# A change to a kernel

A Trainium2 kernel in Tile. Each change is traced through the code before it is run; then its result is given, and at the end why.

## The inputs

From the reference program:

~~~python
D_MODEL = 1024
BATCH = 1
SEQ = 2048
DEPTH = 1
CHUNK = 64
HEAD_DIM = 64
N_HEADS_SB = 4
N_HEADS_CH = 8
CONV_CH = 256
CONV_WIDTH = 3
N_PREV_CHUNKS = 8
BAND = (N_PREV_CHUNKS + 1) * CHUNK
REL_CLIP = 128
Q_BLOCK = 128
D_SB = N_HEADS_SB * HEAD_DIM
D_CH = N_HEADS_CH * HEAD_DIM
D_MIX = D_SB + D_CH + CONV_CH
D_IN = 3 * D_SB + 3 * D_CH + 3 * CONV_CH
N_OUT_GROUPS = D_MIX // HEAD_DIM
D_FF = ((8 * D_MODEL // 3 + 255) // 256) * 256
EPS = 1e-6
kernel_name = "hybrid_stickbreak_chunkattn_shortconv_block"
_drawn_inputs = setup_inputs
def setup_inputs(seed: int = 0) -> dict:
    key = jax.random.key(seed)
    ks = jax.random.split(key, 14)
    f32 = jnp.float32
    def gain(k, n):
        return 1.0 + 0.02 * jax.random.normal(k, (DEPTH, n), f32)
    return {
        "x": jax.random.normal(ks[0], (BATCH, SEQ, D_MODEL), f32),
        "attn_norm_w": gain(ks[1], D_MODEL),
        "w_in": jax.random.normal(ks[2], (DEPTH, D_MODEL, D_IN), f32) * D_MODEL ** -0.5,
        "q_norm_w": gain(ks[3], HEAD_DIM),
        "k_norm_w": gain(ks[4], HEAD_DIM),
        "rel_bias": 0.1 * jax.random.normal(ks[5], (DEPTH, N_HEADS_CH, 2 * REL_CLIP + 1), f32),
        "conv_w": jax.random.normal(ks[6], (DEPTH, CONV_WIDTH, CONV_CH), f32) * CONV_WIDTH ** -0.5,
        "out_norm_w": gain(ks[7], D_MIX),
        "w_out": jax.random.normal(ks[8], (DEPTH, D_MIX, D_MODEL), f32) * D_MIX ** -0.5,
        "ffn_norm_w": gain(ks[9], D_MODEL),
        "w_gate": jax.random.normal(ks[10], (DEPTH, D_MODEL, D_FF), f32) * D_MODEL ** -0.5,
        "w_up": jax.random.normal(ks[11], (DEPTH, D_MODEL, D_FF), f32) * D_MODEL ** -0.5,
        "w_down": jax.random.normal(ks[12], (DEPTH, D_FF, D_MODEL), f32) * D_FF ** -0.5,
    }
def setup_inputs(seed=0):
    import zlib
    import numpy as np
    out = dict(_drawn_inputs(seed))
    spreads = {}
    factors = {'q_norm_w': 4.525,
     'k_norm_w': 5.723,
     'out_norm_w': 3.726,
     'ffn_norm_w': 5.106,
     'rel_bias': 3.528}
    for name, (base, spread) in spreads.items():
        noise = np.random.default_rng([zlib.crc32(name.encode()), seed]).standard_normal(out[name].shape)
        drawn = base * np.exp(spread * noise) if base else spread * noise
        out[name] = __import__('jax').numpy.asarray(drawn.astype(out[name].dtype))
    for name, factor in factors.items():
        out[name] = (out[name] * factor).astype(out[name].dtype)
    return out
~~~

## The kernel

This version passes the check below. Parts that the changes do not touch are left out, as marked.

~~~python
from contextlib import ExitStack
from itertools import chain, islice
import concourse.bass as bass
import concourse.tile as tile
from concourse import mybir
from concourse._compat import with_exitstack
from concourse.masks import make_identity
F32 = mybir.dt.float32
F32R = mybir.dt.float32r
F16 = mybir.dt.float16
BF16 = mybir.dt.bfloat16
I32 = mybir.dt.int32
# ... lines 13 to 15 left out
D = 1024
# ... lines 17 to 23 left out
GRP = 512
CW = 640
def run_all(steps):
    for _ in steps:
        pass
def f32(ap):
    return ap.bitcast(F32)
@with_exitstack
def trunk(ctx: ExitStack, tc: tile.TileContext, x, anw, w_in, qnw, knw, biasx, conv_w, onw, w_out,
          fnw, w_gate, w_up, w_down, out):
    nc = tc.nc
    NTOK = x.shape[0]
    NB = NTOK // 128
    NG = NTOK // GRP
    DFF = w_gate.shape[1]
    NF = DFF // 128
    HALVES = [list(range(NG - 1, NG // 2 - 1, -1)), list(range(NG // 2 - 1, -1, -1))]
# ... lines 41 to 45 left out
    consts = ctx.enter_context(tc.tile_pool(name="consts", bufs=1))
    hp = ctx.enter_context(tc.tile_pool(name="hp", bufs=1))
    wp = ctx.enter_context(tc.tile_pool(name="wp", bufs=4))
    xp = ctx.enter_context(tc.tile_pool(name="xp", bufs=4))
# ... lines 50 to 86 left out
    def bank(name, bufs, cols=512):
        ring = Bank.rings.setdefault(name, [])
        if len(ring) == bufs:
            old = ring.pop(0)
            while not old.done:
                old.force() if old.force is not None else advance(old.piece)
        ring.append(Bank())
        return ps.tile([128, cols], F32, name=name, tag=name, bufs=bufs), ring[-1]
    def acc():
        return bank("acc", 2)
    def sc1():
        return bank("sc", 3)
    def tpb():
        return bank("tp", 2)
    def advance(p):
        before, running[0] = running[0], p
# ... lines 103 to 109 left out
    line = []
# ... lines 111 to 159 left out
    DS = {}
    INV = {}
    def descale(key, i):
        ds, one = DS[key]
        return ds[:, 0:1] if one else ds[:, i:i + 1]
    class Weights:
# ... lines 166 to 170 left out
        def load(self, n):
            if n >= len(self.plan) or n in self.raw or n in self.ready or self.plan[n] in wd:
                return
            shape, one, gain, srcs = block(self.plan[n])
            tiles = []
            for unit in srcs:
                raw = wp.tile([128, D], F32, name="wr", tag="wr", bufs=4)
# ... lines 178 to 182 left out
        def split(self, n):
# ... lines 184 to 186 left out
            if key in wd and n not in self.raw:
                made = []
                for t in wd[key]:
                    w = wp.tile([128, 2, D], F16, name="w16", tag="w16")
# ... lines 191 to 195 left out
            shape, one, gain, srcs = block(key)
# ... lines 197 to 205 left out
            o, bk = tpb()
# ... lines 207 to 219 left out
            ds = consts.tile([128, 2], F32, name=f"ds{len(DS)}")
# ... lines 221 to 227 left out
                w = wp.tile([128, 2, D], F16, name="w16", tag="w16")
# ... lines 229 to 233 left out
        def start(self, n, after=0.0):
# ... lines 235 to 256 left out
    def load_down(f):
        raw = wp.tile([128, D], F32, name="wr", tag="wr", bufs=4)
        nc.sync.dma_start(raw, w_down[f * 128:(f + 1) * 128, :])
        hi = fp.tile([128, D], F32R, name="wh", tag="dw", bufs=4)
        nc.scalar.copy(hi, raw)
        lo = fp.tile([128, D], F32R, name="wl", tag="dw", bufs=4)
        nc.vector.tensor_tensor(lo, raw, f32(hi), ALU.subtract)
        return hi, lo
# ... lines 265 to 267 left out
    def to_T(xn, hh, hl, t):
        cs = slice(t * 128, (t + 1) * 128)
        for i in range(2):
            p, bk = sc1() if stream.paced else tpb()
# ... lines 272 to 275 left out
            def parts(pk=p.rearrange("p (k c) -> p k c", k=4), ks=ks):
                nc.scalar.copy(hh[:, ks, cs], pk)
                nc.vector.tensor_tensor(hl[:, ks, cs], pk, hh[:, ks, cs], ALU.subtract)
            parts = bk.read(parts)
# ... lines 280 to 282 left out
    def gain_row(key):
        w = {"a": anw, "o": onw, "f": fnw}[key]
        gt = xp.tile([128, D], F32, name="gain", tag="gain", bufs=1)
        nc.sync.dma_start(gt, bass.AP(tensor=w.tensor, offset=w.offset, ap=[[0, 128], [1, D]]))
        if key not in GS:
# ... lines 288 to 293 left out
            nc.vector.tensor_scalar(t, t, -1.0, float(2 * 127 + (7 if key == "f" else 9)), op0=ALU.mult, op1=ALU.add)
# ... lines 295 to 300 left out
    def junk():
        return xp.tile([128, D], BF16, name="junk", tag="junk", bufs=1)
    def rms_rows(tiles, gain):
        a = small(2, "sa")
        for i, xt in enumerate(tiles):
            nc.scalar.activation(junk(), xt, AF.Square, accum_out=a[:, i:i + 1])
        yield 0.0
        nc.vector.tensor_scalar(a, a, -0.5 / D, -0.5 * EPS, op0=ALU.mult, op1=ALU.add)
        r = rsqrt(a, 2, "rr")
        for i, xt in enumerate(tiles):
            nc.vector.scalar_tensor_tensor(xt, xt, r[:, i:i + 1], gain, op0=ALU.mult, op1=ALU.mult)
# ... lines 312 to 320 left out
    kd, qd = [{(p, i, j): dp.tile([128, HT], F16, name=f"{n}d{p}_{i}{j}")
               for p in range(6) for i in range(2) for j in range(2)} for n in "kq"]
    vd = {(h, i): dp.tile([128, HT // 128, 4, 2, HD], F16, name=f"vd{h}_{i}")
          for h in range(0, 12, 4) for i in range(2)}
    def where(g):
        return (0, (g - NG // 2) * GRP) if g >= NG // 2 else (1, g * GRP)
    def late_consts():
        for i, w in enumerate((qnw, knw)):
# ... lines 329 to 333 left out
        for i, w in enumerate((qnw, knw)):
# ... lines 335 to 342 left out
        nc.vector.tensor_scalar(t, t, -1.0, float(2 * 127 + 9), op0=ALU.mult, op1=ALU.add)
# ... lines 344 to 350 left out
    class Rows:
        def __init__(self, H, groups, fetch, norm=None):
            self.H, self.fetch, self.norm = H, fetch, norm
            self.todo = [(g, t) for g in groups for t in (0, 2)]
            self.made = set()
            self.got = {}
            self.patient = False
        def get(self, g, t):
            if (g, t) not in self.got:
                self.got[g, t] = [self.fetch(g, b) for b in (t, t + 1)]
            return self.got[g, t]
        def ahead(self):
            if self.todo:
                g, t = self.todo.pop(0)
                if t == 0:
                    self.H[g] = hcols(g)
# ... lines 367 to 369 left out
                if self.norm is not None:
                    yield from self.norm(tiles)
                for b, xt in zip((t, t + 1), tiles):
                    yield from to_T(xt, *self.H[g], b)
                del self.got[g, t]
                self.made.add((g, t))
        def need(self, g, t):
            while (g, t) not in self.made:
                yield from self.ahead()
        def beside(self, steps):
            more = iter(()) if self.patient else self.ahead()
            self.patient = False
            for i, c in enumerate(steps):
                yield c
                if i % 4 == 3:
                    yield from islice(more, 1)
            yield from more
    def normed(key):
        gain = []
        def norm(tiles):
            if not gain:
                gain.append(gain_row(key))
            yield from rms_rows(tiles, gain[0])
        return norm
    def x_rows(H, groups):
        def fetch(g, b):
            xt = xp.tile([128, D], F32, name="xt", tag="xt")
# ... lines 397 to 399 left out
        return Rows(H, groups, fetch, normed("a"))
    def y_rows(H, groups):
        def fetch(g, b):
            yt = xp.tile([128, D], F32, name="yt", tag="xt")
            nc.sync.dma_start(yt, ynd[g * 4 + b])
            return yt
        return Rows(H, groups, fetch)
    def behind(what):
        if stream.paced:
            later(0.8, what)
        else:
            what()
    def proj_T(H, groups, u, use, between=None):
        wh, wl = u
        for g in groups:
            hh, hl = H[g]
            if between is not None and g == groups[-1]:
                yield from between()
            o, bk = acc()
            yield from mm3(o, lambda k: wh[:, k, :], lambda k: wl[:, k, :], lambda k: hh[:, k, :],
                           lambda k: hl[:, k, :], KT)
            behind(bk.read(lambda g=g, o=o: use(g, o)))
    def proj_N(H, groups, units, use, prep=None):
        for g in groups:
            hh, hl = H.get(g, (None, None))
            for t in range(0, 4, 2):
# ... lines 426 to 432 stand in the diff
                        lambda k: units[k // 4][1][:, k % 4], KT, 0.33)
                    for s, cs in ((s, slice((t + s) * 128, (t + s + 1) * 128)) for s in range(2)))
                yield from prep.beside(steps) if prep is not None else steps
                behind(bk.read(lambda g=g, t=t, o=o: use(g, t, o)))
    def put_parts(src, pair, g, d, scale):
        half, c = where(g)
        st = ap.tile([128, 2, 520], F16, name="st", tag="w2")[:, :, :GRP]
        nc.scalar.activation(st[:, 0, :], src, AF.Copy, scale=scale)
        nc.vector.scalar_tensor_tensor(st[:, 1, :], src, scale, st[:, 0, :], op0=ALU.mult, op1=ALU.subtract)
        for part in range(2):
            nc.sync.dma_start(d[pair, half, part][:, c:c + GRP], st[:, part, :])
    def v_block(H, groups, W, c0, head0, prep=None):
        units = W.get(("v", c0))
        if head0 not in VS:
            vs = consts.tile([128, 1], F32, name=f"vs{head0}")
# ... lines 448 to 450 left out
        def use(g, t, o):
            st = ap.tile([128, 2, 4, 2, HD], F16, name="vst", tag="vst")
            ov = o.rearrange("p (n d) -> p n d", d=HD)
            sv = st.rearrange("p b h a d -> p (b h) a d")
            nc.scalar.activation(sv[:, :, 0, :], ov, AF.Copy, scale=DOWN)
            nc.vector.scalar_tensor_tensor(sv[:, :, 1, :], ov, DOWN, sv[:, :, 0, :],
                                           op0=ALU.mult, op1=ALU.subtract)
# ... lines 458 to 460 left out
        yield from proj_N(H, groups, units, use, prep)
    def stick_qk(H, groups, W, pair):
        key = ("qk", pair)
        u = W.get(key)
# ... lines 465 to 471 left out
        for i, d in enumerate((kd, qd)):
            yield from proj_T(H, groups, u[i], lambda g, o, i=i, d=d: put_parts(o, pair, g, d, DOWN))
    def chunk_qk(H, groups, W, pair):
        units = W.get(("cqk", pair))
        qk = {}
        qa = []
        def use(g, t, o):
            s = ap.tile([128, 512], F32, name="qk", tag="w2")
            nc.scalar.activation(s, o, AF.Copy, scale=descale(("cqk", pair), 0))
            sq = ap.tile([128, 520], F32, name="qs", tag="w2")
            nc.gpsimd.tensor_tensor(sq[:, :512], s, s, ALU.mult)
            if t == 0:
                qa.append(small(16, "qa"))
# ... lines 485 to 488 left out
            if t == 2:
                nc.vector.tensor_scalar(a, a, -0.5 / HD, -0.5 * EPS, op0=ALU.mult, op1=ALU.add)
# ... lines 491 to 497 left out
        def finish(g, w, both):
            tp, bk = tpb()
            for b in range(4):
                src = both[b // 2 * 2][:, (b % 2) * 256 + w * 128:(b % 2) * 256 + w * 128 + 128]
                nc.tensor.transpose(tp[:, b * 128:(b + 1) * 128], src, ident)
            put_parts(tp, 2 + pair, g, (qd, kd)[w], nw[:, w:w + 1])
            bk.done = True
        yield from proj_N(H, groups, units, use)
    def conv_block(H, groups, W, b, between=None):
        HC = {}
        GB = {}
        def use_gc(g, o):
            gc = ap.tile([128, 520], F32, name="gc", tag="w2")
            nc.scalar.activation(gc[:, :512], o, AF.Copy, scale=descale(("cx", b), 0))
            HC[g] = gc
        def use_xc(g, o):
# ... lines 514 to 518 left out
            t1 = ap.tile([128, 520], F32, name="t1", tag="w2")
            nc.vector.tensor_scalar(t1[:, :512], hc[:, 0:512], cw[:, b, 2:3], None, op0=ALU.mult)
            nc.vector.scalar_tensor_tensor(t1[:, :512], hc[:, 1:513], cw[:, b, 1:2], t1[:, :512],
                                           op0=ALU.mult, op1=ALU.add)
            nc.vector.scalar_tensor_tensor(t1[:, :512], hc[:, 2:514], cw[:, b, 0:1], t1[:, :512],
                                           op0=ALU.mult, op1=ALU.add)
            GB[g] = t1
        def use_gb(g, o):
            t1 = GB[g]
            nc.vector.scalar_tensor_tensor(t1[:, :512], o, descale(("cb", b), 0), t1[:, :512],
                                           op0=ALU.mult, op1=ALU.mult)
            later(3.0, lambda: finish(g, t1))
        def finish(g, t1):
            tp, bk = tpb()
            for i in range(4):
                nc.tensor.transpose(tp[:, i * 128:(i + 1) * 128], t1[:, i * 128:(i + 1) * 128], ident)
            yc = ap.tile([128, 520], F32, name="yc", tag="w2")
            nc.scalar.copy(yc[:, :512], tp)
            bk.done = True
            for i in range(4):
                nc.sync.dma_start(ydr[g * 4 + i][:, 768 + 128 * b:896 + 128 * b], yc[:, i * 128:(i + 1) * 128])
        u = W.get(("cx", b))
        yield from proj_T(H, groups, u[0], use_gc)
        yield from proj_T(H, groups, u[1], use_xc)
        yield from proj_T(H, groups, W.get(("cb", b))[0], use_gb, between)
    def turned(src, n):
        wh = ap.tile([128, CW], F16, name="wth", tag="wth")
        wl = ap.tile([128, CW], F16, name="wtl", tag="wtl")
        parts = [(0, 3), (3, 5)] if n == 5 else [(0, n)]
        tps = []
        for b0, b1 in parts:
            tps.append(tpb())
# ... lines 551 to 554 left out
        for (tp, bk), (b0, b1) in zip(tps, parts):
            nc.scalar.activation(wh[:, b0 * 128:b1 * 128], tp[:, :(b1 - b0) * 128], AF.Copy, scale=WSC)
        yield
        for (tp, bk), (b0, b1) in zip(tps, parts):
            bk.done = True
            s = slice(b0 * 128, b1 * 128)
            nc.vector.scalar_tensor_tensor(wl[:, s], tp[:, :(b1 - b0) * 128], WSC, wh[:, s], op0=ALU.mult,
                                           op1=ALU.subtract)
        return wh, wl
    def weighted(av, wh, wl, vs, first, last):
        n = len(vs)
        def high(i):
            nc.tensor.matmul(av, wh[:, i * 128:(i + 1) * 128], vs[i], start=first and i == 0,
                             stop=last and i == n - 1 > 0)
        high(0)
        for i, v in enumerate(vs):
            nc.tensor.matmul(av[:, :HD], wl[:, i * 128:(i + 1) * 128], v[:, 0, :], start=False,
                             stop=last and n == 1)
        for i in range(1, n):
            high(i)
    def put_y(T, head, av, f):
        av, bk = av
        yield
        bk.done = True
        u = ap.tile([128, 2 * HD], F32, name="yu", tag="yu")
        nc.scalar.activation(u, av, AF.Copy, scale=f)
# ... lines 581 to 583 left out
    def scores(Q, cols, K, k0, n, diagonal=False):
        q1, q2 = Q
        z, bk = sc1()
# ... lines 587 to 592 left out
    def open_av():
        t, bk = bank("av", 1)
        return t[:, :2 * HD], bk
    def stick_tile(T, head, K, k0, Q, V, cols):
        state = {}
        def piece(b, n):
            N = n * 128
            def steps():
                z, bk = scores(Q, cols, K, (b - k0) * 128, N, b == T)
                yield
                bk.done = True
                be = ap.tile([128, CW], F32, name="be", tag="be")
# ... lines 605 to 620 left out
                av = state["av"]
# ... lines 622 to 624 left out
            return steps(), n
        b = T
# ... lines 627 to 630 left out
    def chunk_tile(T, head, K, k0, Q, V, cols, bias):
        n = min(5, NB - T)
        c0 = (T - k0) * 128
        def steps():
            s = ap.tile([128, CW], F32, name="s", tag="be")
            parts = [(0, 320), (320, 320)] if n == 5 else [(0, n * 128)]
            m = small(2, "m")
            zs = [scores(Q, cols, K, c0 + a, w) for a, w in parts]
            yield
            for i, ((z, bk), (a, w)) in enumerate(zip(zs, parts)):
                bk.done = True
                nc.vector.tensor_tensor_reduce(s[:, a:a + w], z, bias[:, a:a + w], 1.0, NEG, ALU.add,
                                               ALU.max, m[:, i:i + 1])
            nm = small(1, "nm")
            other = m[:, 1:2] if len(parts) == 2 else m[:, 0:1]
            nc.vector.tensor_scalar(nm, m[:, 0:1], other, qks[:, 2:3], op0=ALU.max, op1=ALU.mult)
            yield
            tot = small(1, "tot")
            nc.scalar.activation(s[:, :n * 128], s[:, :n * 128], AF.Exp, bias=nm, scale=qks[:, 1:2],
# ... lines 650 to 657 left out
            av = open_av()
            weighted(av[0], *w, [V[:, T + b - k0] for b in range(n)], True, True)
            yield from put_y(T, head, av, f)
        yield steps(), n
    def attend(half, groups, head):
        k0 = min(groups) * 4
        stick = head < 4
        more = 0 if half == 0 else (HT if stick else 512)
        K = ap.tile([128, HT + more], F16, name="k", tag="k")
        V = ap.tile([128, (HT + more) // 128, 2, HD], F16, name="v", tag="v")
        rows = slice(head % 2 * 64, head % 2 * 64 + 64)
        for j in range(2):
            at = slice(j * 64, j * 64 + 64)
            nc.sync.dma_start(K[at, :HT], kd[head // 2, half, j][rows, :])
            if more:
                nc.sync.dma_start(K[at, HT:], kd[head // 2, 0, j][rows, :more])
        nc.sync.dma_start(V[:, :HT // 128], vd[head // 4 * 4, half][:, :, head % 4])
# ... lines 675 to 682 left out
        for g in groups:
            c = where(g)[1]
            q1 = ap.tile([128, GRP], F16, name="q1", tag="q")
            q2 = ap.tile([128, GRP], F16, name="q2", tag="q")
            for j in range(2):
                src = qd[head // 2, half, j][rows, c:c + GRP]
                for i, q in enumerate((q1, q2)):
                    at = (i + j) % 2 * 64
                    nc.sync.dma_start(q[at:at + 64, :], src)
            for t in range(3, -1, -1):
                T = g * 4 + t
                cols = slice(t * 128, (t + 1) * 128)
                if stick:
                    yield from stick_tile(T, head, K, k0, (q1, q2), V, cols)
                else:
                    yield from chunk_tile(T, head, K, k0, (q1, q2), V, cols, bias)
    def y_fetch(T):
        yt = xp.tile([128, D], F32, name="yt", tag="xt")
        nc.sync.dma_start(yt, ydr[T])
        return yt
    def y_norm(T, yt, gain, tmp):
        a = small(16, "ya")
        for i in range(2):
            sq = tmp()[:, :512]
            nc.scalar.activation(sq, yt[:, i * 512:(i + 1) * 512], AF.Square)
            nc.vector.reduce_sum(a[:, 8 * i:8 * i + 8], sq.rearrange("p (n d) -> p n d", d=HD), axis=AX.X)
        nc.vector.tensor_scalar(a, a, -0.5 / HD, -0.5 * EPS, op0=ALU.mult, op1=ALU.add)
        r = rsqrt(a, 16, "yr")
        yv = yt.rearrange("p (n d) -> p n d", d=HD)
        nc.vector.tensor_tensor(yv, yv, r[:, :, None].to_broadcast([128, 16, HD]), ALU.mult)
        nc.gpsimd.tensor_tensor(yt, yt, gain, ALU.mult)
        nc.sync.dma_start(ynd[T], yt)
    def y_norms(half):
        assert traced[half] == 0, (half, traced)
        groups = HALVES[half]
        gain = gain_row("o")
        for i, g in enumerate(groups):
            for t in range(4):
                def start(T=g * 4 + t):
                    yt = y_fetch(T)
                    later(5.0, lambda: y_norm(T, yt, gain, lambda: ap.tile([128, 520], F32, name="ysq", tag="w2")))
                later(6.0 * (4 * i + t), start)
    def out_proj(H, groups, W, prep):
        for g in groups:
            for cb in range(4):
                cc = slice(cb * 256, (cb + 1) * 256)
                units = W.get(("o", cb))
                def use(g, t, o, cb=cb, cc=cc):
                    xs = xp.tile([128, 2, 256], F32, name="xs", tag="xs", bufs=2)
                    T = g * 4 + t
                    nc.sync.dma_start(xs, x[T * 128:T * 128 + 256, cc].rearrange("(b p) c -> p b c", p=128))
                    nc.vector.scalar_tensor_tensor(xs, o.rearrange("p (b c) -> p b c", b=2),
                                                   descale(("o", cb), 0), xs, op0=ALU.mult, op1=ALU.add)
                    for b in range(2):
                        nc.sync.dma_start(x1d[T + b][:, cc], xs[:, b, :])
                yield from proj_N(H, [g], units, use, prep if cb == 0 else None)
    BS = {}
    def operands(g, tmp, turn):
        hh, hl = hcols(g)
        i = g % len(HALVES[0])
        bx = (hp if i else fp).tile([128, 3, 2, 4, 256], F16, name=f"bx{i}", tag=f"bx{i}", bufs=1)
        hv, lv = (h.rearrange("p k c -> p (k c)").rearrange("p (o j k c) -> p o j k c", o=2, j=2, k=4)
                  for h in (hh, hl))
        B = [hv[:, 0], hv[:, 1], lv[:, 0], lv[:, 1], bx[:, 0], bx[:, 1], bx[:, 2]]
        normf = normed("f")
        tiles = {}
        def fetch(t):
            for b in (t, t + 2):
                tiles[b] = xp.tile([128, D], F32, name="xf", tag="xt")
                nc.sync.dma_start(tiles[b], x1d[g * 4 + b])
        fetch(0)
        yield 0.0
        for t in range(2):
            cs = slice(t * 128, (t + 1) * 128)
            if t == 0:
                fetch(1)
            yield from normf([tiles[t], tiles[t + 2]])
            def turned(xn, i):
                p, bk = turn()
                bk.done = True
                for k in range(4):
                    c = (4 * i + k) * 128
                    nc.tensor.transpose(p[:, k * 128:(k + 1) * 128], xn[:, c:c + 128], ident)
                f = tmp()
                nc.scalar.copy(f, p)
                return f
# ... lines 769 to 797 stand in the diff
    UR = {}
    srcs_u = (w_gate_k, w_up_k)
    def unit_load(p, i):
        UR[p, i] = raws = []
        for f in (2 * p, 2 * p + 1):
            raw = wp.tile([128, D], F32, name="wr", tag="wr", bufs=4)
            nc.sync.dma_start(raw.rearrange("p (k c) -> p k c", k=KT), srcs_u[i][:, :, 128 * f:128 * f + 128])
            raws.append(raw)
    def unit_norm(p, i):
        ss = small(2, "ws", BF16)
        for j, raw in enumerate(UR[p, i]):
            with nc.allow_low_precision(reason="a bound, to a factor of two"):
                nc.scalar.activation(junk(), raw, AF.Square, accum_out=ss[:, j:j + 1])
        return ss
    def unit_scale(p, i, ss):
        o, bk = bank("av", 1) if not stream.paced else tpb()
        bk.done = True
        for j in range(2):
            nc.tensor.matmul(o[:, 0:1], ones, ss[:, j:j + 1], start=j == 0, stop=j == 1)
        t = small(1, "wt")
        sc = consts.tile([128, 1], F32, name=f"us{p}_{i}")
        ds = consts.tile([128, 1], F32, name=f"ud{p}_{i}")
        nc.vector.tensor_scalar(t.bitcast(I32), o[:, 0:1].bitcast(I32), 24, None, op0=ALU.logical_shift_right)
        nc.vector.tensor_scalar(t.bitcast(I32), t.bitcast(I32), -1.0, 203.0, op0=ALU.mult, op1=ALU.add)
        nc.vector.tensor_scalar(sc.bitcast(I32), t.bitcast(I32), 23, None, op0=ALU.logical_shift_left)
        nc.vector.reciprocal(ds, sc)
        nc.vector.tensor_scalar(ds, ds, INV["f"], None, op0=ALU.mult)
        UD[p, i] = sc, ds
    def unit_tiles():
        return (fp.tile([128, 4, 2, 512], F16, name="wa", tag="wa", bufs=2),
                fp.tile([128, 3, 2, 512], F16, name="wb", tag="wb", bufs=2))
    def unit_make(p, i):
        r1, r2 = UR.pop((p, i))
        sc = UD[p, i][0]
        wa, wb = unit_tiles()
        for r in (r1, r2):
            nc.scalar.activation(r, r, AF.Copy, scale=sc)
        a11, a12, a21, a22 = r1[:, :512], r1[:, 512:], r2[:, :512], r2[:, 512:]
# ... lines 836 to 843 stand in the diff
        s1 = made(ALU.add, a21, a22)
        s2 = made(ALU.subtract, s1, a11)
        parts(wa[:, 1], s2)
        parts(wb[:, 0], s1)
# ... lines 848 to 854 stand in the diff
        return wa, wb
    def unit_fetch(p, i):
        wa, wb = unit_tiles()
        for w, t in zip((wa, wb), UW[p, i]):
            nc.sync.dma_start(w, t)
        return wa, wb
    waiting = []
    clock = [0.0]
    done = set()
    def later(after, what):
        waiting.append((clock[0] + after, what))
        waiting.sort(key=lambda w: w[0])
    def beside_of(steps, more, every=8):
        for n, c in enumerate(steps):
            yield c
            if n % every == every - 1:
                yield from islice(more, 1)
        yield from more
    def unit_first():
        for u in ((0, 0), (0, 1)):
            unit_load(*u)
        yield 0.0
        yield 0.0
        ss = [unit_norm(*u) for u in ((0, 0), (0, 1))]
        yield 0.0
        yield 0.0
        for u, v in zip(((0, 0), (0, 1)), ss):
            unit_scale(*u, v)
    def fill():
        H = [{}, {}, {}]
        W = stream
        rows = [x_rows(H[0], HALVES[0]), x_rows(H[1], HALVES[1]), y_rows(H[2], HALVES[0])]
        first = HALVES[0][0]
        half_tile = lambda: ap.tile([128, 520], F32, name="bt", tag="w2")[:, :512]
        for half, groups in enumerate(HALVES):
            if half == 0:
                yield from rows[0].ahead()
                rows[0].patient = True
            yield from v_block(H[half], groups, W, C_VA, 0, rows[half])
            if half == 0:
                late_consts()
            yield from stick_qk(H[half], groups, W, 0)
            later(8.0, lambda half=half: done.add((half, 0)))
            yield from stick_qk(H[half], groups, W, 1)
            later(8.0, lambda half=half: done.add((half, 1)))
            yield from conv_block(H[half], groups, W, 0)
            for p in range(4):
                if half == 1 and p == 0:
                    y_norms(0)
                if p % 2 == 0:
                    yield from v_block(H[half], groups, W, C_VB + 128 * p, 4 + 2 * p)
                yield from chunk_qk(H[half], groups, W, p)
                later(20.0, lambda p=p, half=half: done.add((half, 2 + p)))
            yield from conv_block(H[half], groups, W, 1, rows[half + 1].ahead)
        yield from out_proj(H[2], HALVES[0][:1], W, rows[2])
        yield from beside_of(out_proj(H[2], HALVES[0][1:], W, rows[2]), chain(
            operands(first, half_tile, sc1), unit_first()))
# ... lines 912 to 918 stand in the diff
        start = 3.6 * ng + 4 * unit
        whole = 3.6 * ng + 24 * unit
        src = fill()
        def run(upto):
            while clock[0] < upto:
                c = next(src, None)
                if c is None:
                    while waiting:
                        waiting.pop(0)[1]()
                    return False
                clock[0] += c
                while waiting and waiting[0][0] <= clock[0]:
                    waiting.pop(0)[1]()
            return True
        def count(half):
            bl = [NB - 4 * g - t for g in HALVES[half] for t in range(4)]
# ... lines 935 to 938 left out
        def beat(gap):
# ... lines 940 to 943 left out
            run(clock[0] + gap / 3)
        def stage(p, half, gap):
            beat(gap)
            beat(gap)
            line.append([1, p, half])
            beat(gap)
        for half, groups in enumerate(HALVES):
            pieces, blocks = count(half)
            traced[half] = pieces
# ... lines 953 to 955 left out
            for head in range(12):
                need = (half, head // 2 if head < 4 else 2 + (head - 4) // 2)
                while need not in done:
                    run(clock[0] + 0.5)
                for p in attend(half, groups, head):
                    if origin is None:
                        origin = clock[0]
                        step = (ends[half] - origin + BLK * blocks) / pieces
                    at += 1
                    spent += BLK * p[1]
                    stage(p[0], half, max(0.0, origin + at * step - spent - clock[0]))
        while line:
            beat(1.0)
        run(1e9)
        stream.paced = False
    with tc.tile_pool(name="ap", bufs=1) as ap0:
        class _Pool:
            BUFS = dict(k=2, q=4, be=5, re=2, w2=8, wth=3, wtl=3, v=2, vst=1, yu=2, bias=2)
            def tile(self, shape, dt, name, tag):
                return ap0.tile(shape, dt, name=name, tag=tag, bufs=self.BUFS[tag])
        ap = _Pool()
        with tc.manual_schedule(engines={mybir.EngineType.PE}):
# ... lines 978 to 985 stand in the diff
            ah, al = A[:, 0, ks], A[:, 1, ks]
            bh, bl = B[:, 0, k, :], B[:, 1, k, :]
            nc.tensor.matmul(o, ah, bh, start=k == 0, stop=False)
            nc.tensor.matmul(o, ah, bl, start=False, stop=False)
            nc.tensor.matmul(o, al, bh, start=False, stop=k == 3)
    def q(name, bufs):
        return fp.tile([128, 256], F32, name=name, tag=name, bufs=bufs)
    SG = {}
    G = {}
    class Unit:
# ... lines 996 to 1011 stand in the diff
            bk.done = True
            product(o[:, :256], self.A[n], BS[self.key[0]][n])
# ... lines 1014 to 1020 stand in the diff
            self.u2 = q("u2", 1)
            nc.vector.tensor_tensor(self.u2, o, self.s1, ALU.add)
        def a3(self):
            o = self.mul(4, sc1)
            self.u3 = q("u3", 1)
            nc.vector.tensor_tensor(self.u3, o, self.u2, ALU.add)
        def a4(self):
            self.c_of(self.mul(3, acc), self.s1, 0, 0)
        def a5(self):
# ... lines 1030 to 1039 stand in the diff
            self.c_of(self.mul(6, sc1), self.u2, 0, 1)
            g, p, i = self.key
            if i == 1:
                G[g, p] = []
                for sg in SG.pop((g, p)):
                    gh = fp.tile([128, GRP], F32R, name="gh", tag="gh", bufs=2)
                    gl = fp.tile([128, GRP], F32R, name="gl", tag="gl", bufs=2)
                    nc.scalar.copy(gh, sg)
                    nc.vector.tensor_tensor(gl, sg, f32(gh), ALU.subtract)
                    G[g, p].append((gh, gl))
    X1 = {}
    DW = {}
# ... lines 1052 to 1058 stand in the diff
        for t in ts:
            cs = slice(t * 128, (t + 1) * 128)
            for c in range(2):
# ... lines 1062 to 1075 stand in the diff
            for t in range(4):
                T = g * 4 + t
# ... lines 1078 to 1166 stand in the diff
    from concourse.bass_utils import run_bass_kernel_spmd as _run
    arrays = layout(inputs)
    nc = _bacc.Bacc("TRN2", target_bir_lowering=False, num_devices=1)
    args = [nc.dram_tensor(n, a.shape, mybir.dt.from_np(a.dtype), kind="ExternalInput").ap()
            for n, a in arrays.items()]
    shape = arrays["in_x"].shape
    args.append(nc.dram_tensor("out_0", shape, F32, kind="ExternalOutput").ap())
    with tile.TileContext(nc) as tc:
        trunk(tc, *args)
    r = _run(nc, [arrays], core_ids=[0])
    return np.ascontiguousarray(r.results[0]["out_0"][::-1])[None]
def layout(inputs):
    import numpy as np
    a = {}
    a["in_x"] = np.ascontiguousarray(np.asarray(inputs["x"])[0, ::-1])
    rel = np.clip(np.arange(CW)[None, :] - np.arange(128)[:, None], -128, 128) + 128
# ... lines 1183 to 1189 left out
~~~

## The check

Each version is built for the chip and then run in the instruction-level simulator with its race detector on. The run must end, and the outputs must be finite and agree with the reference within bounds. A version can fail by a data race, a semaphore race, a deadlock, NaN or inf, wrong values, a read of memory that it has not written, or a refusal by the build. The simulator fills memory that was never written with NaN and refuses most reads of bytes that still belong to an earlier tile. Tile gives a tile its slot at its first write; tiles of one tag take their slots in the order in which the code first writes them, while other ready work may be reordered; a deadlock over slots is found when the kernel is built.

## Change 1, to the kernel above

~~~diff
--- before.py
+++ after.py
@@ -426,7 +426,7 @@
                 if prep is not None:
                     yield from prep.need(g, t)
                     hh, hl = H[g]
-                o, bk = acc() if stream.paced else bank("av", 1)
+                o, bk = acc()
                 steps = chain.from_iterable(
                     mm3(o[:, s * 256:(s + 1) * 256], lambda k, cs=cs: hh[:, k, cs],
                         lambda k, cs=cs: hl[:, k, cs], lambda k: units[k // 4][0][:, k % 4],
@@ -769,29 +769,29 @@
             def parts(o, f):
                 fv = f.rearrange("p (k c) -> p k c", k=4)
                 nc.scalar.copy(B[o][:, 0, :, cs], fv)
-                nc.gpsimd.tensor_tensor(B[o][:, 1, :, cs], fv, B[o][:, 0, :, cs], ALU.subtract)
-            def less(a, b):
-                f = tmp()
-                nc.vector.tensor_tensor(f, a, b, ALU.subtract)
-                return f
+                (nc.vector if o % 2 else nc.gpsimd).tensor_tensor(B[o][:, 1, :, cs], fv, B[o][:, 0, :, cs],
+                                                                  ALU.subtract)
+            def less(a, b, into):
+                nc.vector.tensor_tensor(into, a, b, ALU.subtract)
+                return into
             b11 = turned(tiles[t], 0)
             yield 0.45
             parts(0, b11)
             b12 = turned(tiles[t + 2], 0)
             yield 0.45
-            t1 = less(b12, b11)
+            t1 = less(b12, b11, b11)
             parts(2, t1)
             b22 = turned(tiles[t + 2], 1)
             yield 0.45
             parts(6, b22)
-            t3 = less(b22, b12)
+            t3 = less(b22, b12, b12)
             parts(4, t3)
-            t2 = less(b22, t1)
+            t2 = less(b22, t1, t1)
             parts(1, t2)
             b21 = turned(tiles[t], 1)
             yield 0.45
             parts(3, b21)
-            parts(5, less(b21, t2))
+            parts(5, less(b21, t2, b21))
         BS[g] = B
     UD = {}
     UW = {}
@@ -836,8 +836,8 @@
         def parts(dst, f):
             nc.scalar.copy(dst[:, 0, :], f)
             nc.gpsimd.tensor_tensor(dst[:, 1, :], f, dst[:, 0, :], ALU.subtract)
-        def made(op, a, b):
-            f = fp.tile([128, 512], F32, name="S", tag="S", bufs=4)
+        def made(op, a, b, f=None):
+            f = s_tile() if f is None else f
             nc.vector.tensor_tensor(f, a, b, op)
             return f
         parts(wa[:, 0], a11)
@@ -848,7 +848,7 @@
         parts(wa[:, 3], a12)
         parts(wa[:, 2], made(ALU.subtract, a11, a21))
         parts(wb[:, 1], a22)
-        parts(wb[:, 2], made(ALU.subtract, a12, s2))
+        parts(wb[:, 2], made(ALU.subtract, a12, s2, s2))
         UW[p, i] = wd["u", p, i] = [dp.tile([128, n, 2, 512], F16, name=f"u{p}_{i}{n}") for n in (4, 3)]
         for w, t in zip((wa, wb), UW[p, i]):
             nc.sync.dma_start(t, w)
@@ -912,7 +912,7 @@
     HALF = [("v", C_VA), ("qk", 0), ("qk", 1), ("cx", 0), ("cb", 0), ("v", C_VB), ("cqk", 0), ("cqk", 1),
             ("v", C_VB + 256), ("cqk", 2), ("cqk", 3), ("cx", 1), ("cb", 1)]
     OUT = [("o", cb) for cb in range(4)]
-    stream = Weights(HALF * 2 + OUT * NG)
+    stream = Weights(HALF * 2 + OUT * len(HALVES[0]))
     def weave():
         ng = len(HALVES[0])
         unit = 5.2 * ng
@@ -978,8 +978,6 @@
             weave()
     fp = ctx.enter_context(tc.tile_pool(name="fp", bufs=1))
     NP = NF // 2
-    order = [g for groups in HALVES for g in groups]
-    units = [(g, p, i) for g in order for p in range(NP) for i in range(2)]
     def product(o, A, B):
         for k in range(4):
             ks = slice(k * 128, (k + 1) * 128)
@@ -996,16 +994,18 @@
         def __init__(self, g, p, i, w):
             self.key = g, p, i
             self.A = [(w[0], w[0], w[1], w[0], w[0], w[1], w[1])[o][:, (0, 1, 0, 3, 2, 1, 2)[o]] for o in range(7)]
-        def got(self, f, t, c):
+        def c_of(self, o, u, f, t):
             g, p, i = self.key
             ds = UD[p, i][1]
-            if i == 0:
-                if (g, p) not in SG:
-                    SG[g, p] = [fp.tile([128, 512], F32, name="sg", tag="sg", bufs=2) for _ in range(2)]
+            if (g, p) not in SG:
+                SG[g, p] = [fp.tile([128, 512], F32, name="sg", tag="sg", bufs=4) for _ in range(2)]
             sg = SG[g, p][f][:, t * 256:(t + 1) * 256]
             if i == 0:
-                nc.scalar.activation(sg, c, AF.Silu, scale=ds)
+                nc.vector.tensor_tensor(sg, o, u, ALU.add)
+                nc.scalar.activation(sg, sg, AF.Silu, scale=ds)
             else:
+                c = q("c", 1)
+                nc.vector.tensor_tensor(c, o, u, ALU.add)
                 nc.vector.scalar_tensor_tensor(sg, sg, ds, c, op0=ALU.mult, op1=ALU.mult)
         def mul(self, n, where):
             o, bk = where()
@@ -1014,7 +1014,7 @@
             return o[:, :256]
         def a1(self):
             o = self.mul(0, acc)
-            self.s1 = q("s1", 2)
+            self.s1 = q("s1", 1)
             nc.scalar.copy(self.s1, o)
         def a2(self):
             o = self.mul(1, sc1)
@@ -1030,10 +1030,6 @@
             o = self.mul(2, sc1)
             self.c_of(o, self.u3, 1, 1)
             nc.vector.tensor_tensor(self.u2, o, self.u2, ALU.add)
-        def c_of(self, o, u, f, t):
-            c = q("c", 2)
-            nc.vector.tensor_tensor(c, o, u, ALU.add)
-            self.got(f, t, c)
         def b1(self):
             self.c_of(self.mul(5, sc1), self.u3, 1, 0)
         def b2(self):
@@ -1052,7 +1048,10 @@
     def x1_load(g):
         X1[g] = []
         for t in range(4):
-            x1 = fp.tile([128, D], F32, name="x1", tag="x1", bufs=4)
+            if g % 2:
+                x1 = fp.tile([128, D], F32, name="x1", tag="x1", bufs=4)
+            else:
+                x1 = f32(wp.tile([128, 2, D], F16, name="w16", tag="w16").rearrange("p j c -> p (j c)"))
             nc.sync.dma_start(x1, x1d[g * 4 + t])
             X1[g].append(x1)
     def down(g, p, ts):
@@ -1062,14 +1061,14 @@
                 cc = slice(c * 512, (c + 1) * 512)
                 o, bk = tpb()
                 bk.done = True
-                for j, ((gh, gl), (wh, wl)) in enumerate(zip(G[g, p], DW[g, p])):
+                for j, ((gh, gl), (wh, wl)) in enumerate(zip(G[g, p], DW[p])):
                     nc.tensor.matmul(o, gh[:, cs], wh[:, cc], start=j == 0, stop=False)
                     nc.tensor.matmul(o, gh[:, cs], wl[:, cc], start=False, stop=False)
                     nc.tensor.matmul(o, gl[:, cs], wh[:, cc], start=False, stop=j == 1)
                 x1 = X1[g][t][:, cc]
                 nc.vector.tensor_tensor(x1, o, x1, ALU.add)
     def s_tile():
-        return fp.tile([128, 512], F32, name="S", tag="S", bufs=4)
+        return fp.tile([128, 512], F32, name="S", tag="S", bufs=3)
     def y_side():
         gain = gain_row("o")
         for g in HALVES[1]:
@@ -1078,89 +1077,104 @@
                 yt = y_fetch(T)
                 yield
                 yield
-                y_norm(T, yt, gain, lambda: fp.tile([128, 512], F32, name="ysq", tag="S", bufs=4))
+                y_norm(T, yt, gain, lambda: fp.tile([128, 512], F32, name="ysq", tag="S", bufs=3))
                 yield
-    def proj_side(g):
-        H = {}
-        yield from out_proj(H, [g], stream, y_rows(H, [g]))
-    def operands_side(g):
-        yield from operands(g, s_tile, tpb)
-    second = HALVES[1]
-    sides = {}
-    for n, g in enumerate(order):
-        steps = []
-        if n == 0:
-            steps.append(y_side())
-        if n + 1 < len(order):
-            nxt = order[n + 1]
-            if nxt in second:
-                steps.append(proj_side(nxt))
-            steps.append(operands_side(nxt))
-        sides[g] = chain.from_iterable(steps)
-    def run_side(g, n):
-        for _ in islice(sides[g], n):
-            pass
-    def ffn():
-        run = {}
+    def store(g):
+        for t in range(4):
+            T = g * 4 + t
+            nc.sync.dma_start(out[T * 128:(T + 1) * 128, :], X1[g][t])
+    def ffn(half, sides, tail):
+        first, other = HALVES[half]
+        weights = [(p, i) for p in range(NP) for i in range(2)]
+        turns = [(g, 0, i) for g in (first, other) for i in range(2)]
+        turns += [(g, p, i) for p in range(1, NP) for i in range(2) for g in (first, other)]
+        new = half == 0
+        made = {}
         norms = {}
-        made = {}
-        made[units[0]] = unit_make(0, 0)
-        made[units[1]] = unit_make(0, 1)
-        for n in (2, 3):
-            if n < len(units):
-                unit_load(*units[n][1:])
-        x1_load(order[0])
+        started = set()
+        sides, rest = sides
+        def side(n):
+            for _ in islice(sides if g == first and p == 0 else rest, n):
+                pass
+        def begin(n):
+            if n in started or n >= len(weights):
+                return
+            started.add(n)
+            made[weights[n]] = unit_make(*weights[n]) if new else unit_fetch(*weights[n])
+        begin(0)
+        DW[0] = [load_down(f) for f in (0, 1)]
+        begin(1)
+        for w in range(2, 4 if new else 0):
+            unit_load(*weights[w])
+        for g in HALVES[half]:
+            x1_load(g)
         last = None
-        n1 = 2 * NP
-        for n, u in enumerate(units):
+        due = []
+        split = 0
+        for n, u in enumerate(turns):
             g, p, i = u
-            new = n < n1 - 2
-            if new and units[n + 2] not in norms:
-                norms[n + 2] = unit_norm(*units[n + 2][1:])
-            if g not in BS:
-                run_all(sides[units[n - 1][0]])
-            U = Unit(g, p, i, made.pop(u))
+            w = weights.index((p, i))
+            todo = due.pop(0) if due else None
+            if g == other and p == 0 and i == 0:
+                run_all(sides)
+            U = Unit(g, p, i, made[p, i])
             U.a1()
             if last is not None:
                 last.b1()
                 last.b2()
+                lg, lp, li = last.key
+                if li == 1:
+                    due += [(lg, lp, (0, 1)), (lg, lp, (2, 3))]
+            if todo is not None:
+                tg, tp, ts = todo
+                down(tg, tp, ts)
+                if ts[0] == 2:
+                    del G[tg, tp]
+                    if tg == other:
+                        del DW[tp]
+                        if tp + 1 < NP:
+                            DW[tp + 1] = [load_down(f) for f in (2 * tp + 2, 2 * tp + 3)]
+            if (g == first and p > 0) or (g == other and (p, i) == (0, 1)):
+                if w + 1 in norms:
+                    unit_scale(*weights[w + 1], norms.pop(w + 1))
+                begin(w + 1)
+            if new and g == other:
+                if 4 <= w + 3 < len(weights):
+                    unit_load(*weights[w + 3])
+                if w + 2 < len(weights):
+                    norms[w + 2] = unit_norm(*weights[w + 2])
             U.a2()
-            per = 3 if n >= n1 else 2
-            run_side(g, per)
+            side(3)
             U.a3()
-            run_side(g, per)
+            side(3)
             U.a4()
-            if new:
-                unit_scale(*units[n + 2][1:], norms.pop(n + 2))
-            if n + 2 < len(units):
-                nu = units[n + 2]
-                made[nu] = unit_make(*nu[1:]) if new else unit_fetch(*nu[1:])
-            prev = (g, p - 1) if p else (order[order.index(g) - 1], NP - 1)
-            if prev in G:
-                down(*prev, (0, 1) if i == 0 else (2, 3))
-            if i == 1:
-                if prev in G:
-                    del G[prev], DW[prev]
-                    if p == 0:
-                        for t in range(4):
-                            T = prev[0] * 4 + t
-                            nc.sync.dma_start(out[T * 128:(T + 1) * 128, :], X1[prev[0]][t])
-                        x1_load(g)
-                DW[g, p] = [load_down(f) for f in (2 * p, 2 * p + 1)]
-            if n + 4 < n1:
-                unit_load(*units[n + 4][1:])
+            side(3)
             U.a5()
-            run_side(g, per)
             last = U
         last.b1()
         last.b2()
-        g = order[-1]
-        down(g, NP - 1, range(4))
-        for t in range(4):
-            T = g * 4 + t
-            nc.sync.dma_start(out[T * 128:(T + 1) * 128, :], X1[g][t])
+        due += [(*last.key[:2], (0, 1)), (*last.key[:2], (2, 3))]
+        for tg, tp, ts in due:
+            down(tg, tp, ts)
+            for _ in islice(tail, 4):
+                pass
+            if (tg, ts[0]) == (first, 2):
+                store(first)
+        store(other)
+        run_all(rest)
+        run_all(tail)
+    def between():
+        W = stream2
+        H = {}
+        a, b = HALVES[1]
+        rows = y_rows(H, HALVES[1])
+        yield from out_proj(H, [a], W, rows)
+        yield from beside_of(out_proj(H, [b], W, rows), operands(a, s_tile, tpb))
+    stream2 = Weights(OUT * 2)
+    stream2.paced = False
     with tc.manual_schedule(engines={mybir.EngineType.PE}):
-        ffn()
+        ffn(0, (operands(HALVES[0][1], s_tile, tpb), y_side()), between())
+        ffn(1, (operands(HALVES[1][1], s_tile, tpb), iter(())), iter(()))
 def kernel(**inputs):
     import numpy as np
     import concourse.bacc as _bacc
~~~

### Trace

1. The hunks in diff order.
- `proj_N`: the PSUM tile always comes from `acc()`, tag "acc", 2 banks.
- `operands`: `less` writes in place; odd parts use `nc.vector`.
- `unit_make`: `made` takes an optional output; tag "S".
- `stream` plan: `OUT` repeated for two groups instead of `NG`.
- `order` and `units` are removed.
- `Unit`: `got` is merged into `c_of`; "sg" goes 2 to 4, "c" 2 to 1, "s1" 2 to 1.
- `x1_load`: even g takes tag "w16" of pool `wp`.
- `down`: `DW[p]` replaces `DW[g, p]`.
- `s_tile` and "ysq": "S" goes 4 to 3.
- `ffn` is rewritten per half, with `store`, `between`, `stream2` and a `tail`.

2. Space. "sg" grows by two tiles of 2048 B, +4096. "S" loses one of 2048 B, "s1" and "c" one each of 1024 B, -4096. The net is 0, and "x1" and "w16" keep four buffers of 4096 B each. An F16 tile [128, 2, 1024] is 4096 B per partition, and viewed as F32 it is [128, 1024], the width of the `x1d` rows. The sum closes.

3. In-place operands. `t1 = less(b12, b11, b11)` comes after `parts(0, b11)`; `t3` overwrites b12 after its last use in `t1`; `t2 = less(b22, t1, t1)` follows `parts(2, t1)`. Values: t1 = b12-b11, t3 = b22-b12, t2 = b22-t1, and `less(b21, t2, b21)` is b21-t2, all as before. Do three "S" slots suffice for four tiles? b11 stays live as t2 when b21 is written, but b12 is dead after `parts(4, t3)`. Slots come from a free pool, so b21 can take b12's. In `unit_make` s1, s2 and a11-a21 make three, and the last result goes into s2. Both parts engines read SBUF only.

4. `Unit`. For i = 0 the sum goes from PSUM into `sg` on VectorE, then Silu in place; for i = 1 `c` multiplies `sg`. One PSUM input per vector instruction. `U.a1()` writes the new s1 before `last.b1()`, but the previous s1 was last read in `a4`; u2 and u3 are last read by `last.b1/b2`, traced before the new `a2/a3`. Closed.

5. Schedule. NG = 2048/512 = 4, so `HALVES = [[3, 2], [1, 0]]`. In `ffn(0)` first = 3 and other = 2. Turns: (3,0,0), (3,0,1), (2,0,0), (2,0,1), (3,1,0), (2,1,0), (3,1,1), (2,1,1), and so on. `SG` holds two groups of two, matching four "sg" buffers.
"gh" has two: G[2,0] is traced at turn 4, while `down(3, 0, (2, 3))` is popped at that same turn 4, and `down(2, 0, ...)` at turns 5 and 6. The copies into "gh" can be delayed until then without holding any earlier PE instruction. `DW[1]` is loaded at turn 6, after the last reader of `DW[0]`; the first reader of `DW[1]` is at turn 8. No cycle here.

6. Raw weights, tag "wr", four slots. Weights 2 and 3 fill them; weight 4 is loaded at turn 3 (after `begin(2)`), weight 5 at turn 5 (after `begin(3)` at turn 4). `load_down` at turn 6 takes weight 4's slots, released by `begin(4)` traced later in turn 6. What stands between on PE is `unit_scale` of weight 4, whose norm was traced at turn 5, and none of it needs `DW[1]`. Closed.

7. The new tenant of "w16". `x1_load(2)` in `ffn(0)` takes four tiles of tag "w16". `wp` has `bufs=4`, so all four slots hold X1[2]. Each is added to by `down(2, p, ...)`, and last read by `store(other)`, so its release follows that store. Does anything else need "w16" before then?

8. End of `ffn(0)`. The last turns are (3, NP-1, 1) and (2, NP-1, 1). The final turn's `todo` is taken before its `due +=`; earlier entries have been popped. After the loop `due` is (3, (0,1)), (3, (2,3)), (2, (0,1)), (2, (2,3)). Per entry: `down(tg, tp, ts)`, then four steps of `tail`, which is `between()`. `store(other)` stands after the whole loop.

9. The first step of `between()` enters `out_proj(H, [1], stream2, rows)`, whose line `units = W.get(("o", cb))` runs at once. `stream2` is a fresh object. The printed lines of `split` make the units in new `wp.tile([128, 2, D], F16, name="w16", tag="w16")` tiles on both branches, reload and fresh split. `get` is left out, but the printed sources of units are these tiles. Their first writes come after X1[2]'s and need slots that all belong to X1[2].

10. Does PE reach matmuls on those units before it has issued `down(2, ...)`? Then `prep.need(1, 0)` runs `ahead`, which yields through `to_T` for two tiles of two halves each. Yields inside `to_T` and `mm3` are partly left out; with one per half, four steps use up `need`. `prep.beside(steps)` then advances `mm3`, whose first matmuls read `units[0]`. There are eight tail steps before `down(2, NP-1, (0, 1))` and twelve before `down(2, NP-1, (2, 3))`. `mm3`'s cost 0.33 and `beside`'s `i % 4 == 3` both suit several yields per chain, so output-projection matmuls enter PE order within those steps.

11. Could PE step over them? The call is inside `tc.manual_schedule(engines={mybir.EngineType.PE})`, so PE keeps the written order, and the Trainium skill's TensorE page says matmuls start and complete in program order. Other engines may be reordered, but that does not help: the units' write waits for X1[2]'s release, the release for `store(2)`, the store for the adds in `down(2, ...)`, those adds for PE matmuls written behind the output-projection matmuls, and these for the units. That is a closed cycle.

12. Remaining places. In `ffn(1)` the tail is empty, and "w16" has no competing user when X1[0] is loaded. `proj_N` on "acc" adds a same-tag rotation whose readers are traced by `behind`.

13. Weighing. Values, space and the other tags hold on the printed lines. The four "w16" slots held by X1[2] while `between()` asks for weight units ahead of the last `down(2, ...)` form a cycle on any order of the other engines, depending only on hidden yield counts in `to_T` and `mm3`. The forecast is a slot deadlock, found at build.

Verdict before the run: it deadlocks (chance of passing: 12 in 100).

### Result

The version deadlocked.

~~~text
DeadlockException: Deadlock detected!
Tile w16_25452 (needed by I-25453, InstDMACopy from kernel.py::191) is waiting for a slot of tag 'w16' (without tag= or offset=, a tile's tag is its name) of pool 'wp' (bufs=4); all of that tag's slots are held by w16_17699, w16_17701, w16_17703, w16_17705.
Tile xs_25829 (needed by I-25830, InstDMACopy from kernel.py::733) is waiting for a slot of tag 'xs' (without tag= or offset=, a tile's tag is its name) of pool 'xp' (bufs=2); all of that tag's slots are held by xs_25679, xs_25771.
Tile gain_26811 (needed by I-26812, InstDMACopy from kernel.py::286) is waiting for a slot of tag 'gain' (without tag= or offset=, a tile's tag is its name) of pool 'xp' (bufs=1); all of that tag's slots are held by gain_26186.
Tile wh_26740 (needed by I-26741, InstTensorCopy from kernel.py::261) is waiting for a slot of tag 'dw' of pool 'fp' (bufs=4); all of that tag's slots are held by wh_25307, wh_25313, wl_25309, wl_25315.
Tile wa_27301 (needed by I-27303, InstDMACopy from kernel.py::859) is waiting for a slot of tag 'wa' (without tag= or offset=, a tile's tag is its name) of pool 'fp' (bufs=2); all of that tag's slots are held by wa_26734, wa_26750.
Tile wb_27302 (needed by I-27304, InstDMACopy from kernel.py::859) is waiting for a slot of tag 'wb' (without tag= or offset=, a tile's tag is its name) of pool 'fp' (bufs=2); all of that tag's slots are held by wb_26735, wb_26751.
Tile wr_28461 (needed by I-28462, InstDMACopy from kernel.py::259) is waiting for a slot of tag 'wr' (without tag= or offset=, a tile's tag is its name) of pool 'wp' (bufs=4); all of that tag's slots are held by wr_26738, wr_26744, wr_27739, wr_27745.
Tile yt_25703 (needed by I-25704, InstDMACopy from kernel.py::404) is waiting for a slot of tag 'xt' of pool 'xp' (bufs=4); all of that tag's slots are held by yt_25466, yt_25468, yt_25699, yt_25701.
If the tiles on a line above must be live at the same time, raise bufs= for their tag or give some of them another tag.
[cut]
~~~

## Trying a fix

Steps 7 to 11 found it. `w16_25452` is the reload in `split` for `between()`; the holders `w16_17699` to `w16_17705` are `X1[2]`. Repair: give "w16" to the group stored first, and start `tail` only after that store, keeping the overlap with `down(2, ...)`.

~~~diff
--- before.py
+++ after.py
@@ -1049,5 +1049,5 @@
         X1[g] = []
         for t in range(4):
-            if g % 2:
+            if g % 2 == 0:
                 x1 = fp.tile([128, D], F32, name="x1", tag="x1", bufs=4)
             else:
@@ -1157,8 +1157,9 @@
         for tg, tp, ts in due:
             down(tg, tp, ts)
-            for _ in islice(tail, 4):
-                pass
             if (tg, ts[0]) == (first, 2):
                 store(first)
+            if (tg, ts[0]) != (first, 0):
+                for _ in islice(tail, 4):
+                    pass
         store(other)
         run_all(rest)
~~~

`X1[3]` now holds "w16", and `store(first)` and all of `down(3, ...)` precede the first tail step, so the weight units wait only on earlier PE work. In `ffn(1)`, `X1[1]` follows the last unit of `stream2`, and `X1[0]` follows `store(2)`. Space is unchanged. The risk is a second cycle in `between()` that this one hid, likely over "xt" with rows and `operands` interleaved, or a fault in the second half, which no run has reached. Chance of passing: 74 in 100.

The patched version passed the check.

The run confirms that the two hunks together let the build, which had stopped in the ordering, finish and the outputs agree; the patched version was not run on a chip. It cures the fault for the check. It gives up the four tail steps after the first `due` entry, so nothing of `between()` stands ahead of the last `down(3, ...)`. Neither hunk was run alone, so the guard's need is not proven. Whether the four steps that it delays reach a matmul on the units depends on left-out yields.

## Why change 1 failed

The rule comes from the code and the message: a slot frees only after its holder's last reader, and a PE stream in written order cannot step past matmuls whose operands wait for that slot. Before the change `x1_load` used its own tag "x1" for every group, so no residual tile could keep a weight unit out of "w16".

On a chip. The build stops while the instructions are being ordered, so no program exists and nothing reaches a chip.

The trace in hindsight. The forecast of a slot deadlock was right, and steps 7 to 11 decided it. Step 10 rested on left-out lines of `ahead`, `to_T` and `mm3`, and step 9 on the left-out `get`. The message settles the second, as the waiting tile belongs to the reload's DMA. It supports the first, since the "dw" tiles that the last downs read were never released. The patched version passed with the three "S" slots and the "acc" tile kept, so no second fault showed.

To carry over. When a change parks long-lived tiles in another tag's slots, find the last reader that releases them and check that no later tile that needs those slots feeds matmuls placed, in a manually ordered PE stream, ahead of the matmuls that this reader waits for.
